# A change to a kernel

A Trainium2 kernel in raw Bass. Each change is traced through the code before it is run; then its result is given, and at the end why.

## The inputs

From the reference program:

~~~python
D_MODEL = 1024
BATCH = 1
SEQ = 256
DEPTH = 1
CHUNK = 64
N_PAST_CHUNKS = 8
BAND = (N_PAST_CHUNKS + 1) * CHUNK
ATT_HEADS = 8
ATT_HEAD_DIM = 64
ATT_WIDTH = ATT_HEADS * ATT_HEAD_DIM
MAX_REL = 256
N_REL = 2 * MAX_REL + 1
DN_HEADS = 4
DN_HEAD_DIM = 128
DN_WIDTH = DN_HEADS * DN_HEAD_DIM
CONV_K = 4
D_FF = 4 * D_MODEL
EPS = 1e-6
SPLITS = [ATT_WIDTH, 2 * ATT_WIDTH, 3 * ATT_WIDTH,
          3 * ATT_WIDTH + 3 * DN_WIDTH,
          3 * ATT_WIDTH + 4 * DN_WIDTH,
          3 * ATT_WIDTH + 4 * DN_WIDTH + DN_HEADS]
IN_COLS = 3 * ATT_WIDTH + 4 * DN_WIDTH + 2 * DN_HEADS
RET_HEADS = 4
RET_DK = 128
RET_DV = 256
RET_CHUNK = 128
DIFF_HEADS = 4
DIFF_DK = 128
DIFF_DV = 256
Q_BLOCK = 128
ROPE_THETA = 10000.0
N_GROUPS = 4
EXPERTS_PER_GROUP = 8
N_EXPERTS = 32
TOP_K = 2
D_EXPERT = 512
MOE_BLOCK = 128
RET_QK = 512
RET_V = 1024
DIFF_QK = 1024
DIFF_V = 1024
IN_OFFSETS = (512, 1024, 2048, 3072, 4096, 5120, 6144, 7168)
D_IN = 8192
_drawn_inputs = setup_inputs
def setup_inputs(seed=0):
    out = dict(first_inputs(seed))
    for name, value in second_inputs(seed + 1).items():
        if name != "x":
            out[name + "_2"] = value
    return out
def setup_inputs(seed=0):
    import zlib
    import numpy as np
    out = dict(_drawn_inputs(seed))
    spreads = {}
    factors = {'norm_mix_2': 4.327,
     'lam_k2_2': 7.211,
     'diff_norm_2': 8.0,
     'norm_ffn_2': 3.318,
     'b_router_group_2': 4.919,
     'b_router_expert_2': 6.381,
     'norm_final_2': 2.945}
    for name, (base, spread) in spreads.items():
        noise = np.random.default_rng([zlib.crc32(name.encode()), seed]).standard_normal(out[name].shape)
        drawn = base * np.exp(spread * noise) if base else spread * noise
        out[name] = __import__('jax').numpy.asarray(drawn.astype(out[name].dtype))
    for name, factor in factors.items():
        out[name] = (out[name] * factor).astype(out[name].dtype)
    return out
~~~

## The kernel

This version passes the check below. Parts that the changes do not touch are left out, as marked.

~~~python
import numpy as np
import concourse.bass as bass
from concourse import mybir
from contextlib import ExitStack
P = 128
T = 2
D = 1024
KT = D // P
WC = 512
SLOT = KT * WC
EPS = 1e-6
NEG = -1e30
AH, AD = 8, 64
NREL = 513
MAXREL = 256
DH, DD = 4, 128
C = 64
FF = 4096
RH, RK, RV = 4, 128, 256
E, EG, NG, DE = 32, 8, 4, 512
SL = 64
CAP = 64
NOVER = -(-(T * P - CAP) // SL)
LEVELS = [2, 4, 8, 16, 32]
THETA = 10000.0
NROWS = 18
LAMI = 0.8 - 0.6
CONST = {}
# ... lines 29 to 33 left out
    def put(name, a):
        a = np.asarray(a, np.float32).reshape(P, -1)
        CONST[name] = (sum(x.shape[1] for x in parts), a.shape[1])
        parts.append(a)
# ... lines 38 to 61 left out
COLS = [("c", 8), ("mix", 8), ("attout", 4), ("dnout", 1), ("ffn", 8), ("nmix", 8), ("nffn", 8),
        ("dnorm", 2), ("bada", 48), ("qg", 1), ("kg", 1), ("lam", 4)]
def program(nc, g, out):
    fp32, fp32r, i32 = mybir.dt.float32, mybir.dt.float32r, mybir.dt.int32
    ALU, ACT, AX = mybir.AluOpType, mybir.ActivationFunctionType, mybir.AxisListType
    ctx = ExitStack()
    with ctx:
        base_of = {}
        def sb(name, n, dt=fp32):
            base_of[name] = -(-nc.sbuf_base // 32) * 32
            return ctx.enter_context(nc.sbuf_tensor(name, [P, n], dt))
        ncon = g["const"].shape[1]
        NR = 4
        ring = sb("ring", NR * SLOT)
        con = sb("con", ncon)
        X = sb("X", T * D)
# ... lines 78 to 86 left out
        NA = 26780
        arena = sb("arena", NA)
        def rounded(name, n, at=0):
            return nc.alloc_sbuf_tensor_at(f"{name}_r{at}", [P, n], fp32r, offset=base_of[name] + 4 * at)
        ringR, actR, tokR = rounded("ring", NR * SLOT), rounded("actT", KT * T * P), rounded("tok", T * D)
        banks = [ctx.enter_context(nc.psum_tensor(f"bank{i}", [P, 512], fp32)) for i in range(8)]
        def K(name):
            o, n = CONST[name]
            return con[:, o:o + n]
        ident, ones, flip = K("ident"), K("ones"), K("flip")
# ... lines 97 to 100 left out
        NCOL = o
        def col(name, i=0, n=1):
            return colA[:, colat[name] + i:colat[name] + i + n]
        at = {"n": 0}
        def sm(n):
            at["n"] += n
            assert at["n"] <= 464
            return small[:, at["n"] - n:at["n"]]
        def ar(o, n):
            assert o + n <= NA, (o, n)
            return arena[:, o:o + n]
        X3 = X[:, :].rearrange("p (t d) -> p t d", t=T)
        tok3 = tok[:, :].rearrange("p (t d) -> p t d", t=T)
        aT = actT[:, :].rearrange("p (k n) -> p k n", k=KT)
        def slot(i):
            return ring[:, (i % NR) * SLOT:(i % NR + 1) * SLOT]
# ... lines 117 to 120 left out
        DQ, DK, DV = ar(4096, 1024), ar(5120, 1024), ar(6144, 1024)
        R0 = 7168
        CW = T * P + 3
# ... lines 124 to 133 left out
        KB, KBE, KTL, QD = [ar(R0 + 1024 * i, 1024) for i in range(4)]
        kT, kbT, qT, qdT = [ar(R0 + 4096 + 1024 * i, 1024) for i in range(4)]
        ET, AT, MT, DI, DT, YY, AM, VAL, KC, VN = [ar(R0 + 8192 + 1024 * i, 1024) for i in range(10)]
        ST = ar(R0 + 18432, 512)
# ... lines 138 to 144 left out
        NH = 3
# ... lines 146 to 152 left out
        KZ = ar(18432, 512)
        sT = ar(18944, 1024)
        KV = ar(19968, 1024)
# ... lines 156 to 164 left out
        xg = ar(2048, 512)
        gex2, hid = ar(2560, 256), ar(2816, 256)
        hidT = ar(3072, 256)
        Pm = ar(3328, T * SL)
        PwD = [ar(3456 + 256 * i, 256) for i in range(2)]
        RW = ar(4832, 4 * (E + 1))
        cur = ar(4968, 4)
        sel = ar(4976, 64)
        flagf = ar(5040, 2)
        PT = [[ar(5100 + 256 * (2 * i + j), 256) for j in range(2)] for i in range(2)]
        ysb = ar(6124, 512)
        cnt = ar(6640, 32)
        ZT = [ar(6680, 256)] * 2
# ... lines 178 to 180 left out
        XS = 9216
# ... lines 182 to 190 left out
        EPSC = sm(1)
# ... lines 192 to 196 left out
        names = """x_in rows_in const_in vec_in bias_in pos_in wr_in fin_in ff2_used
# ... lines 198 to 204 left out
                 rank_req sel_ready rw_ready w_high w_rest half_used t_high t_rest p_ready moe_exp moe_hid moe_zero y_sum flag_ready
                 over_go over_w over_p over_x over_xg over_g over_e over_a over_t over_te over_d over_y over_sc""".split()
        S = {n: ctx.enter_context(nc.semaphore(n)) for n in names}
        w_in = [ctx.enter_context(nc.semaphore(f"w_in{i}")) for i in range(NR)]
        wx_in = [ctx.enter_context(nc.semaphore(f"wx_in{i}")) for i in range(2)]
        full = [ctx.enter_context(nc.semaphore(f"bank_full{i}")) for i in range(8)]
        read = [ctx.enter_context(nc.semaphore(f"bank_read{i}")) for i in range(8)]
# ... lines 212 to 217 left out
        NW = len(order)
# ... lines 219 to 222 left out
        def weights(kind, c):
            s = slot(place[(kind, c)])
            return s.rearrange("p (k n) -> p k n", k=4 if kind == "ff2" else KT)
# ... lines 226 to 229 left out
        def by_columns(kind, c):
            return kind == "ff1" or (kind == "win" and c in (3, 4, 5))
        by_rows = [x for x in halves if not by_columns(*x[:2]) and x[2] == 0]
        def half(i, src=ring):
            kind, c, h = halves[i]
            o = place[(kind, c)] % NR * SLOT
            s = src[:, o:o + SLOT]
            hi = (high1 if i < F1 else high)[i % NH]
            if by_columns(kind, c):
                return v3(s, KT)[:, :, h * 256:(h + 1) * 256], v3(hi, KT)
            return v3(s[:, h * 2048:(h + 1) * 2048], 2), v3(hi, 2)
        def wait_used(eng, i):
            kind, c, h = halves[i]
            if by_columns(kind, c):
                wait_full(eng, f"z{2 * c + h}" if kind == "ff1" else f"dp{c - 3}_{h}")
            elif h == 0:
                eng.wait_ge(S["half_used"], by_rows.index((kind, c, h)) + 1)
            elif kind == "ff2" and c < 7:
                eng.wait_ge(S["ff2_used"], c + 1)
            else:
                wait_full(eng, last_job[place[(kind, c)]])
        SPLIT_T = {"n1T": 0, "n2T": 1, "n3T": 2}
        def mslot(s):
            return slot(s) if s < NR else xslots[s - NR]
        def moe_in(s, it):
            return (w_in[s], 16 * (NW // NR + 1) + 16 * it) if s < NR else (wx_in[s - NR], 16 + 16 * it)
        BX, BG, BH, BO = range(4)
        last_job = {}
        uses, where, base = [0] * 8, {}, [0] * 8
        def job(name):
            b = sum(uses) % 8
            uses[b] += 1
            where[name] = (b, uses[b])
            return where[name]
        def wait_full(eng, name):
            b, u = where[name]
            eng.wait_ge(full[b], u)
            return banks[b]
        def wait_read(eng, name):
            b, u = where[name]
            eng.wait_ge(read[b], u)
        def done(ins, name):
            ins.then_inc(read[where[name][0]], 1)
        def bc(ap, n):
            return ap.unsqueeze(2).to_broadcast([P, ap.shape[1], n])
        def bm(ap, k):
            return ap.unsqueeze(1).to_broadcast([P, k, ap.shape[1]])
        def v3(ap, k):
            return ap.rearrange("p (k n) -> p k n", k=k)
        block = ctx.enter_context(nc.Block())
        @block.tensor
        def _(pe):
            mm = nc.tensor.matmul
            def begin(name):
                b, u = job(name)
                if u > 1:
                    pe.wait_ge(read[b], u - 1)
                return banks[b]
            def end(ins, name):
                ins.then_inc(full[where[name][0]], 1)
            def need(kind, c):
                n = place[(kind, c)]
                pe.wait_ge(w_in[n % NR], 16 * (n // NR + 1))
                return weights(kind, c)
            def transposes(name, src):
                for j in range(4):
                    bk = begin(f"{name}{j}")
                    for k in range(2):
                        for t in range(T):
                            i = nc.tensor.transpose(bk[:, (2 * k + t) * P:(2 * k + t + 1) * P],
                                                    src[:, t, (2 * j + k) * P:(2 * j + k + 1) * P], ident)
                    end(i, f"{name}{j}")
            def wait_actT(name):
                for j in range(4):
                    wait_read(pe, f"{name}{j}")
            def tok_product(kind, c, name, cols=WC):
                w = need(kind, c)
                for t in range(T):
                    bk = begin(f"{name}{t}")
                    for k in range(KT):
                        i = mm(bk[:, 0:cols], aT[:, k, t * P:(t + 1) * P], w[:, k, 0:cols], start=(k == 0), stop=(k == KT - 1))
                    end(i, f"{name}{t}")
                last_job[place[(kind, c)]] = f"{name}1"
# ... lines 313 to 327 left out
            def mm3(o, l, r, start, stop):
                mm(o, l[0], r[0], start=start, stop=False)
                mm(o, l[0], r[1], start=False, stop=False)
                return mm(o, l[1], r[0], start=False, stop=stop)
            def wait_split(kind, c, h):
                pe.wait_ge(S["w_rest"], hat[(kind, c, h)] + 1)
                rest, hi = half(hat[(kind, c, h)], ringR)
                return hi, rest
# ... lines 336 to 592 left out
            ROPE = {0: 0, 1: 1, 6: 2, 7: 3, 8: 4, 9: 5}
            def rope_transposes(x):
                for t in range(T):
                    pe.wait_ge(S["rope_out"], 2 * x + t + 1)
                    n = f"rT{x}{t}"
                    bk = begin(n)
                    for h in range(RH):
                        i = nc.tensor.transpose(bk[:, h * P:(h + 1) * P],
                                                ropeO[:, t * 512 + h * P:t * 512 + (h + 1) * P], ident)
                    end(i, n)
# ... lines 603 to 718 left out
            for b in range(8):
                pe.wait_ge(read[b], base[b])
            for t in range(T):
                for hh in range(2):
                    wait_read(pe, f"hb{t}{hh}")
            pe.wait_ge(S["moe_zero"], 1)
            def gather():
                for k in range(KT):
                    for t in range(T):
                        i = mm(banks[BX][:, k * SL:(k + 1) * SL], tok3[:, t, k * P:(k + 1) * P],
                               Pm[:, t * SL:(t + 1) * SL], start=(t == 0), stop=(t == 1))
                return i
            def gate_up(wg, wu):
                for m, w in ((0, wg), (1, wu)):
                    for k in range(KT):
                        for hf in range(2):
                            i = mm(banks[BG][hf * SL:(hf + 1) * SL, m * 256:(m + 1) * 256], xg[:, k * SL:(k + 1) * SL],
                                   w[:, k, hf * 256:(hf + 1) * 256], start=(k == 0), stop=(k == KT - 1))
                return i
            def turn(pw):
                for j in range(2):
                    nc.tensor.transpose(banks[BH][:, j * P:(j + 1) * P], hid[:, j * P:(j + 1) * P], ident)
                for t in range(T):
                    i = nc.tensor.transpose(banks[BH][:, 256 + t * P:256 + (t + 1) * P], pw[:, t * P:(t + 1) * P], ident)
                return i
            def down(wd):
                for f in range(4):
                    o = (f % 2) * P + (f // 2) * SL
                    for hf in range(2):
                        i = mm(banks[BO][hf * SL:(hf + 1) * SL, :], hidT[:, o:o + SL], wd[:, f, hf * 512:(hf + 1) * 512],
                               start=(f == 0), stop=(f == 3))
                return i
            def scatter(pt, start=False, stop=False):
                for j in range(4):
                    t, hh = j // 2, j % 2
                    i = mm(banks[4 + j][:, :], pt[hh][:, t * P:(t + 1) * P], ysb, start=start, stop=stop,
                           skip_group_check=True)
                return i
            scatter(PT[1], start=True)
            pe.wait_ge(S["p_ready"], 1)
            gather().then_inc(full[BX], 1)
            with pe.Fori(0, E // 2) as it:
                for u in range(2):
                    e = 2 * it + u
                    pe.wait_ge(*moe_in(3 * u, it))
                    pe.wait_ge(*moe_in(3 * u + 1, it))
                    pe.wait_ge(read[BX], base[BX] + 2 * it + (u + 1))
                    pe.wait_ge(S["moe_hid"], 2 * it + (u + 1))
                    gate_up(v3(mslot(3 * u), KT), v3(mslot(3 * u + 1), KT)).then_inc(full[BG], 1)
                    pe.wait_ge(S["p_ready"], 2 * it + (u + 2))
                    gather().then_inc(full[BX], 1)
                    pe.wait_ge(S["moe_hid"], 2 * it + (u + 2))
                    pe.wait_ge(read[BO], base[BO] + 2 * it + u)
                    pe.wait_ge(read[BH], base[BH] + 2 * it + u)
                    turn(PwD[u]).then_inc(full[BH], 1)
                    scatter(PT[1 - u])
                    pe.wait_ge(*moe_in(3 * u + 2, it))
                    pe.wait_ge(read[BH], base[BH] + 2 * it + (u + 1))
                    down(v3(mslot(3 * u + 2), 4)).then_inc(full[BO], 1)
            pe.wait_ge(read[BO], base[BO] + E)
            scatter(PT[1]).then_inc(S["over_go"], 1)
            pe.wait_ge(S["flag_ready"], 1)
            over = pe.value_load(flagi[0:1, 0:1], min_val=0, max_val=1)
            with pe.If(over > 0):
                with pe.Fori(0, E) as e:
                    pe.wait_ge(S["over_w"], 48 * e + 48)
                    for k in range(NOVER):
                        n = NOVER * e + (k + 1)
                        pe.wait_ge(S["over_p"], n)
                        gather().then_inc(S["over_x"], 1)
                        pe.wait_ge(S["over_xg"], n)
                        gate_up(v3(mslot(0), KT), v3(mslot(1), KT)).then_inc(S["over_g"], 1)
                        pe.wait_ge(S["over_a"], n)
                        turn(PwD[0]).then_inc(S["over_t"], 1)
                        pe.wait_ge(S["over_te"], n)
                        down(v3(mslot(2), 4)).then_inc(S["over_d"], 1)
                        pe.wait_ge(S["over_y"], n)
                        i = scatter(PT[0])
                        i.then_inc(S["over_sc"], 1)
            pe.wait_ge(S["flag_ready"], 1)
            scatter(ZT, stop=True).then_inc(S["y_sum"], 1)
        steps = {"dve_step": 0, "act_step": 0, "pool_step": 0}
        def chain(eng, ins, name):
            steps[name] += 1
            ins.then_inc(S[name], 1)
            eng.wait_ge(S[name], steps[name])
        GAIN = {"n1T": lambda k: (col("mix", k), None),
# ... lines 806 to 813 left out
        def _(act):
            A = nc.scalar.activation
            def step(ins):
                chain(act, ins, "act_step")
            def copy(o, i):
                return A(o, i, ACT.Copy)
            def rows(name, src, i=0):
                r = colat[name] + i
                act.dma_start(rowsA[r:r + src.shape[0], 0:src.shape[1]], src).then_inc(S["rows_in"], 16)
# ... lines 823 to 834 left out
            def inv_rms(o, i, n, width):
                step(A(lnv[:, 0:n], i, ACT.Ln, scale=1.0 / width, bias=EPSC))
                return A(o, lnv[:, 0:n], ACT.Exp, scale=-0.5)
            def norm(name, sem=None, counts=()):
                for t in range(T):
                    if sem:
                        act.wait_ge(S[sem], counts[t])
                    step(A(tok3[:, t, :], X3[:, t, :], ACT.Square, accum_out=ss[:, t:t + 1]))
                inv_rms(rstd, ss, T, D).then_inc(S[f"{name}_rs"], 1)
# ... lines 844 to 865 left out
            def t_high(j):
                A(aH[:, 2 * j:2 * j + 2, :], aT[:, 2 * j:2 * j + 2, :], ACT.Copy).then_inc(S["t_high"], 1)
            def w_high(i):
                kind, c, h = halves[i]
                n = place[(kind, c)]
                if h == 0:
                    act.wait_ge(w_in[n % NR], 16 * (n // NR + 1))
                if i >= NH:
                    wait_used(act, i - NH)
                w, hi = half(i)
                A(hi, w, ACT.Copy).then_inc(S["w_high"], 1)
# ... lines 877 to 907 left out
            def mod_row(n):
                for _ in range(n):
                    c = mods[0]
                    mods[0] += 1
                    bk = wait_full(act, f"mod{c}")
                    done(copy(mrow[:, c * P:(c + 1) * P], bk[:, 0:P]), f"mod{c}")
# ... lines 914 to 1010 left out
            def rope_evac(x):
                for t in range(T):
                    bk = wait_full(act, f"rT{x}{t}")
                    done(copy(qkT2[:, x, :, t * P:(t + 1) * P], v3(bk[:, :], 4)), f"rT{x}{t}")
            ROPE = {0: 0, 1: 1, 6: 2, 7: 3, 8: 4, 9: 5}
# ... lines 1016 to 1081 left out
            for t in range(T):
                for hh in range(2):
                    bk = wait_full(act, f"hb{t}{hh}")
                    done(copy(tok3[:, t, hh * 512:(hh + 1) * 512], bk[:, :]), f"hb{t}{hh}")
            act.wait_ge(S["moe_zero"], 1)
            def out_turned(pt):
                copy(hidT, banks[BH][:, 0:256])
                copy(pt[0][0:SL, :], banks[BH][0:SL, 256:512])
                return copy(pt[1][SL:P, :], banks[BH][SL:P, 256:512])
            act.wait_ge(full[BX], base[BX] + 1)
            copy(xg, banks[BX][:, :]).then_inc(read[BX], 1)
            with act.Fori(0, E // 2) as it:
                for u in range(2):
                    act.wait_ge(full[BG], base[BG] + 2 * it + (u + 1))
                    act.wait_ge(S["moe_hid"], 2 * it + (u + 1))
                    A(gex2, banks[BG][:, 0:256], ACT.Sigmoid).then_inc(S["moe_exp"], 1)
                    act.wait_ge(full[BX], base[BX] + 2 * it + (u + 2))
                    copy(xg, banks[BX][:, :]).then_inc(read[BX], 1)
                    act.wait_ge(full[BH], base[BH] + 2 * it + (u + 1))
                    act.wait_ge(full[BO], base[BO] + 2 * it + u)
                    out_turned(PT[u]).then_inc(read[BH], 1)
                    act.wait_ge(full[BO], base[BO] + 2 * it + (u + 1))
                    copy(ysb, banks[BO][:, :]).then_inc(read[BO], 1)
            act.wait_ge(S["flag_ready"], 1)
            over = act.value_load(flagi[0:1, 0:1], min_val=0, max_val=1)
            with act.If(over > 0):
                with act.Fori(0, E) as e:
                    for k in range(NOVER):
                        n = NOVER * e + (k + 1)
                        act.wait_ge(S["over_x"], n)
                        copy(xg, banks[BX][:, :]).then_inc(S["over_xg"], 1)
                        act.wait_ge(S["over_g"], n)
                        A(gex2, banks[BG][:, 0:256], ACT.Sigmoid).then_inc(S["over_e"], 1)
                        act.wait_ge(S["over_t"], n)
                        out_turned(PT[0]).then_inc(S["over_te"], 1)
                        act.wait_ge(S["over_d"], n)
                        copy(ysb, banks[BO][:, :]).then_inc(S["over_y"], 1)
            act.wait_ge(S["y_done"], 1)
            norm("n5")
            act.wait_ge(S["out_done"], 1)
            for t in range(T):
                act.dma_start(out[0, t * P:(t + 1) * P, :], tok3[:, t, :]).then_inc(S["store"], 16)
            act.wait_ge(S["store"], 16 * T)
        @block.vector
        def _(dve):
            V = nc.vector
            TS, TT, STT = V.tensor_scalar, V.tensor_tensor, V.scalar_tensor_tensor
            def step(ins):
                chain(dve, ins, "dve_step")
            def tt(o, a, b, op):
                step(TT(o, a, b, op))
            def norm_tok(name):
                dve.wait_ge(S[f"{name}_rs"], 1)
                for t in range(T):
                    TS(tok3[:, t, :], X3[:, t, :], rstd[:, t:t + 1], None, ALU.mult).then_inc(S[f"{name}_tok"], 1)
# ... lines 1137 to 1155 left out
            def w_rest(i):
                dve.wait_ge(S["w_high"], i + 1)
                w, hi = half(i)
                TT(half(i, ringR)[0], w, hi.bitcast(fp32), ALU.subtract).then_inc(S["w_rest"], 1)
# ... lines 1160 to 1358 left out
            def add_x(name, c, t, sem):
                bk = wait_full(dve, name)
                xs = X3[:, t, c * 512:(c + 1) * 512]
                TT(xs, bk[:, :], xs, ALU.add).then_inc(S[sem], 1)
                return bk
# ... lines 1364 to 1387 left out
            ROPE = {0: 0, 1: 1, 6: 2, 7: 3, 8: 4, 9: 5}
# ... lines 1389 to 1437 left out
            def head_norm(i):
                tt(sq2, tok[:, :], tok[:, :], ALU.mult)
                V.tensor_reduce(n_ss[:, 0:8], v3(sq2, 8), AX.X, ALU.add).then_inc(S["head_ss"], 1)
                dve.wait_ge(S["head_rs"], i + 1)
# ... lines 1442 to 1515 left out
            G, EL = l2[:, :, 0:4], l2[:, :, 4:36]
# ... lines 1517 to 1531 left out
            def first_best(h, m):
                step(V.tensor_reduce(m, v3(mel, 2), AX.X, ALU.max))
                tt(h, v3(mel, 2), bc(m, E), ALU.is_equal)
                tt(h, h, bm(K("prio"), 2), ALU.mult)
                step(V.tensor_reduce(gm, h, AX.X, ALU.max))
                tt(h, h, bc(gm, E), ALU.is_equal)
# ... lines 1538 to 1547 left out
            tt(w2, w1, e2, ALU.mult)
            TT(v3(sel, 2), h1, h2, ALU.add).then_inc(S["sel_ready"], 1)
            dve.wait_ge(S["sel_ready"], 1)
            tt(h1, h1, bc(w1, E), ALU.mult)
            tt(h2, h2, bc(w2, E), ALU.mult)
# ... lines 1553 to 1555 left out
            for b in (PT[0][0], PT[0][1], PT[1][0], PT[1][1], ysb, ZT[0]):
                step(V.memset(b, 0.0))
            dve.sem_inc(S["moe_zero"], 1)
# ... lines 1559 to 1564 left out
            step(TS(flagf[:, 0:1], flagf[:, 0:1], float(CAP), None, ALU.is_gt))
            V.tensor_copy(flagi[:, 0:1], flagf[:, 0:1]).then_inc(S["flag_ready"], 1)
            def place_slots(pw, sem):
                for t in range(T):
                    TS(Pm[:, t * SL:(t + 1) * SL], iota, cur[:, t:t + 1], None, ALU.is_equal)
                for t in range(T):
                    for j in range(2):
                        o = (2 * t + j) * SL
                        i = TS(pw[:, o:o + SL], iota, cur[:, t:t + 1], cur[:, 2 + t:3 + t], ALU.is_equal, ALU.mult)
                i.then_inc(sem, 1)
            def silu_mult(link, sem):
                link(TT(gex2, banks[BG][:, 0:256], gex2, ALU.mult))
                TT(hid, banks[BG][:, 256:512], gex2, ALU.mult).then_inc(sem, 1)
            iota = K("iota")[:, 0:SL]
            step(V.tensor_copy(cur, RW[:, 0:4]))
            place_slots(PwD[0], S["p_ready"])
            dve.sem_inc(S["moe_hid"], 1)
            with dve.Fori(0, E // 2) as it:
                for u in range(2):
                    local = [0]
                    def link(ins):
                        local[0] += 1
                        ins.then_inc(S["hid_step"], 1)
                        dve.wait_ge(S["hid_step"], 4 * it + (2 * u + local[0]))
                    dve.wait_ge(full[BX], base[BX] + 2 * it + (u + 1))
                    dve.wait_ge(S["p_ready"], 2 * it + (u + 1))
                    dve.wait_ge(full[BH], base[BH] + 2 * it + u)
                    link(TS(cur, RW[:, bass.ds(8 * it + 4 * (u + 1), 4)], 1.0, None, ALU.mult))
                    place_slots(PwD[1 - u], S["p_ready"])
                    dve.wait_ge(S["moe_exp"], 2 * it + (u + 1))
                    silu_mult(link, S["moe_hid"])
                    dve.wait_ge(S["moe_hid"], 2 * it + (u + 2))
            over = dve.value_load(flagi[0:1, 0:1], min_val=0, max_val=1)
            with dve.If(over > 0):
                dve.wait_ge(S["over_go"], 1)
                with dve.Fori(0, E) as e:
                    for k in range(NOVER):
                        local = [0]
                        def link(ins):
                            local[0] += 1
                            ins.then_inc(S["over_step"], 1)
                            dve.wait_ge(S["over_step"], 3 * NOVER * e + (3 * k + local[0]))
                        if k:
                            dve.wait_ge(S["over_sc"], NOVER * e + k)
                        link(TS(cur, RW[:, bass.ds(4 * e, 4)], 1.0, None, ALU.mult))
                        link(TS(cur[:, 0:2], cur[:, 0:2], -float(CAP + SL * k), None, ALU.add))
                        place_slots(PwD[0], S["over_p"])
                        dve.wait_ge(S["over_e"], NOVER * e + (k + 1))
                        silu_mult(link, S["over_a"])
                        dve.wait_ge(S["over_a"], NOVER * e + (k + 1))
                    dve.wait_ge(S["over_sc"], NOVER * e + NOVER)
                    dve.sem_inc(S["over_go"], 1)
            dve.wait_ge(S["y_sum"], 1)
# ... lines 1618 to 1633 left out
            def row_in(dst, src, sem):
                pool.dma_start(dst, src.to_broadcast([P, src.shape[1]])).then_inc(S[sem], 16)
# ... lines 1636 to 1668 left out
        def _(sp):
            def src_of(kind, c):
                w = wsrc[kind][0]
                if kind == "ff2":
                    return w[c * 512:(c + 1) * 512, :].rearrange("(k p) n -> p k n", p=P)
                cols = min(WC, w.shape[1] - c * WC)
                return w[:, c * WC:c * WC + cols].rearrange("(k p) n -> p k n", p=P)
            for t in range(T):
                sp.dma_start(X3[:, t, :], g["x"][0, t * P:(t + 1) * P, :]).then_inc(S["x_in"], 16)
            for n, (kind, c) in enumerate(order):
                if n == 1:
                    sp.wait_ge(S["x_in"], 32)
                    sp.wait_ge(S["const_in"], 16)
                    sp.wait_ge(S["rows_in"], 16 * NROWS)
                if n >= NR:
                    k0, c0 = order[n - NR]
                    if k0 == "ff2" and c0 < 7:
                        sp.wait_ge(S["ff2_used"], c0 + 1)
                    else:
                        wait_full(sp, last_job[n - NR])
                src = src_of(kind, c)
                sp.dma_start(weights(kind, c)[:, :, 0:src.shape[2]], src).then_inc(w_in[n % NR], 16)
            exps = (g["w_exp_gate_2"][0], g["w_exp_up_2"][0], g["w_exp_down_2"][0])
            def expert_load(s, e):
                m = s % 3
                w = exps[m]
                src = w[bass.ds(e, 1), :, :].rearrange("o (k p) n -> p (o k) n", p=P)
                ins = sp.dma_start(v3(mslot(s), 4 if m == 2 else KT), src)
                ins.then_inc(w_in[s] if s < NR else wx_in[s - NR], 16)
            for s in range(6):
                if s < NR:
                    wait_full(sp, last_job[NW - NR + s])
                else:
                    sp.wait_ge(S["n4_tok"], 2)
                expert_load(s, s // 3)
            with sp.Fori(0, E // 2 - 1) as it:
                for s in range(6):
                    u, m = s // 3, s % 3
                    b = BO if m == 2 else BG
                    sp.wait_ge(full[b], base[b] + 2 * it + (u + 1))
                    expert_load(s, 2 * it + (u + 2))
            sp.wait_ge(S["flag_ready"], 1)
            over = sp.value_load(flagi[0:1, 0:1], min_val=0, max_val=1)
            with sp.If(over > 0):
                with sp.Fori(0, E) as e:
                    sp.wait_ge(S["over_go"], e + 1)
                    for m in range(3):
                        src = exps[m][bass.ds(e, 1), :, :].rearrange("o (k p) n -> p (o k) n", p=P)
                        sp.dma_start(v3(mslot(m), 4 if m == 2 else KT), src).then_inc(S["over_w"], 16)
_INS = ("x mix_norm_gain w_in att_q_gain att_k_gain rel_bias att_out_gain dn_conv_w dn_a_log dn_dt_bias dn_out_gain "
# ... lines 1719 to 1721 left out
def kernel(**inputs):
# ... lines 1723 to 1728 left out
    for name in _INS:
        a = _np.ascontiguousarray(inputs[name])
        arrays[f"in_{name}"] = a
        g[name] = nc.dram_tensor(f"in_{name}", a.shape, _mybir.dt.from_np(a.dtype), kind="ExternalInput").ap()
    a = constants()
    arrays["in_const"] = a
    g["const"] = nc.dram_tensor("in_const", a.shape, _mybir.dt.from_np(a.dtype), kind="ExternalInput").ap()
    out = nc.dram_tensor("out_0", (1, T * P, D), _mybir.dt.float32, kind="ExternalOutput").ap()
# ... lines 1737 to 1740 left out
~~~

## The check

Each version is built for the chip and then run in the instruction-level simulator with its race detector on. The run must end, and the outputs must be finite and agree with the reference within bounds. A version can fail by a data race, a semaphore race, a deadlock, NaN or inf, wrong values, a read of memory that it has not written, or a refusal by the build. The simulator fills memory that was never written with NaN and refuses most reads of bytes that still belong to an earlier tile. The race detector takes semaphore waits and drains, with what follows from them, as order. Queue order serves between TensorE's matmuls and transposes, except in the row-tile case below; on another engine it does not order a compute instruction's write after an earlier compute instruction's read, whatever the distance. It also counts as data races, when nothing orders them, two engines on one PSUM bank and 32-partition quadrant, reads included; two matmuls from different row tiles of one tiling mode into one bank and quadrant; and two Pool instructions in which different Q7 cores both read or both write the same 16 partitions, the cores being counted from each operand's start partition. A wait on an engine's compute instruction covers its earlier compute instructions. Most reads of SBUF or PSUM bytes last written under another tensor's name are refused, padding included.

## Change 1, to the kernel above

~~~diff
--- before.py
+++ after.py
@@ -162,19 +162,18 @@
         wr = ar(4096, 8 * 36).rearrange("p (k n) -> p k n", k=KT)
         lg, rt, rt2, rt3, rs8, Wt = [ar(4400 + 72 * i, 72) for i in range(6)]
         Wt = Wt[:, 0:64]
-        xg = ar(2048, 512)
-        gex2, hid = ar(2560, 256), ar(2816, 256)
-        hidT = ar(3072, 256)
-        Pm = ar(3328, T * SL)
-        PwD = [ar(3456 + 256 * i, 256) for i in range(2)]
-        RW = ar(4832, 4 * (E + 1))
-        cur = ar(4968, 4)
-        sel = ar(4976, 64)
-        flagf = ar(5040, 2)
-        PT = [[ar(5100 + 256 * (2 * i + j), 256) for j in range(2)] for i in range(2)]
-        ysb = ar(6124, 512)
-        cnt = ar(6640, 32)
-        ZT = [ar(6680, 256)] * 2
+        xg = ar(2048, 1024)
+        gex2, hid = ar(3072, 256), ar(3328, 256)
+        turned = ar(3584, 512)
+        hidT, PT = turned[:, 0:256], turned[:, 256:512]
+        RW = ar(4832, 4 * (E + 2))
+        cur = ar(4968, 16)
+        sel = ar(4984, 64)
+        flagf = ar(5048, 2)
+        cnt = ar(5052, 32)
+        Pm = ar(5088, T * P)
+        Pw = ar(5344, T * P)
+        ysb = [ar(5600 + 512 * i, 512) for i in range(2)]
         G2 = ar(7168, 1024)
         fing = ar(8192, 1024)
         scaled = ar(0, 2048)
@@ -202,8 +201,8 @@
                  z_relu z_done x2_new rope_out kz_done st_done g_exp head_ss head_rs r_tok p_max p_exp a_done
                  lam_prod lam_exp m_done diag x3_new router_req router_exp w_moe y_zero
                  wr_free fin_free out_done store hid_step over_step
-                 rank_req sel_ready rw_ready w_high w_rest half_used t_high t_rest p_ready moe_exp moe_hid moe_zero y_sum flag_ready
-                 over_go over_w over_p over_x over_xg over_g over_e over_a over_t over_te over_d over_y over_sc""".split()
+                 rank_req sel_ready rw_ready w_high w_rest half_used t_high t_rest p_ready moe_exp moe_hid moe_zero flag_ready
+                 hid_ready over_go over_w over_p over_x over_xg over_g over_e over_a over_t over_te over_d over_y over_sc""".split()
         S = {n: ctx.enter_context(nc.semaphore(n)) for n in names}
         w_in = [ctx.enter_context(nc.semaphore(f"w_in{i}")) for i in range(NR)]
         wx_in = [ctx.enter_context(nc.semaphore(f"wx_in{i}")) for i in range(2)]
@@ -722,24 +721,28 @@
                 for hh in range(2):
                     wait_read(pe, f"hb{t}{hh}")
             pe.wait_ge(S["moe_zero"], 1)
-            def gather():
-                for k in range(KT):
+            def gather(ks, n, at):
+                for k in ks:
                     for t in range(T):
-                        i = mm(banks[BX][:, k * SL:(k + 1) * SL], tok3[:, t, k * P:(k + 1) * P],
-                               Pm[:, t * SL:(t + 1) * SL], start=(t == 0), stop=(t == 1))
+                        i = mm(banks[BX][:, at * n:(at + 1) * n], tok3[:, t, k * P:(k + 1) * P],
+                               Pm[:, t * P:t * P + n], start=(t == 0), stop=(t == 1))
+                    at += 1
                 return i
-            def gate_up(wg, wu):
+            def gate_up(wg, wu, n, u):
                 for m, w in ((0, wg), (1, wu)):
                     for k in range(KT):
                         for hf in range(2):
-                            i = mm(banks[BG][hf * SL:(hf + 1) * SL, m * 256:(m + 1) * 256], xg[:, k * SL:(k + 1) * SL],
+                            i = mm(banks[BG][hf * SL:(hf + 1) * SL, m * 256:(m + 1) * 256],
+                                   xg[:, k * n + u * SL:k * n + (u + 1) * SL],
                                    w[:, k, hf * 256:(hf + 1) * 256], start=(k == 0), stop=(k == KT - 1))
                 return i
-            def turn(pw):
+            def turn_hid():
                 for j in range(2):
-                    nc.tensor.transpose(banks[BH][:, j * P:(j + 1) * P], hid[:, j * P:(j + 1) * P], ident)
-                for t in range(T):
-                    i = nc.tensor.transpose(banks[BH][:, 256 + t * P:256 + (t + 1) * P], pw[:, t * P:(t + 1) * P], ident)
+                    i = nc.tensor.transpose(banks[BH][:, j * P:(j + 1) * P], hid[:, j * P:(j + 1) * P], ident)
+                return i
+            def turn_weights():
+                for t in range(T):
+                    i = nc.tensor.transpose(banks[BH][:, 256 + t * P:256 + (t + 1) * P], Pw[:, t * P:(t + 1) * P], ident)
                 return i
             def down(wd):
                 for f in range(4):
@@ -748,35 +751,50 @@
                         i = mm(banks[BO][hf * SL:(hf + 1) * SL, :], hidT[:, o:o + SL], wd[:, f, hf * 512:(hf + 1) * 512],
                                start=(f == 0), stop=(f == 3))
                 return i
-            def scatter(pt, start=False, stop=False):
-                for j in range(4):
-                    t, hh = j // 2, j % 2
-                    i = mm(banks[4 + j][:, :], pt[hh][:, t * P:(t + 1) * P], ysb, start=start, stop=stop,
+            def scatter(t, start=False, stop=False):
+                for hh in range(2):
+                    i = mm(banks[4 + 2 * t + hh][:, :], PT[:, t * P:(t + 1) * P], ysb[hh], start=start, stop=stop,
                            skip_group_check=True)
                 return i
-            scatter(PT[1], start=True)
+            for t in range(T):
+                scatter(t, start=True)
             pe.wait_ge(S["p_ready"], 1)
-            gather().then_inc(full[BX], 1)
+            gather(range(4), P, 0).then_inc(full[BX], 1)
+            pe.wait_ge(read[BX], base[BX] + 1)
+            gather(range(4, 8), P, 0).then_inc(full[BX], 1)
             with pe.Fori(0, E // 2) as it:
-                for u in range(2):
-                    e = 2 * it + u
-                    pe.wait_ge(*moe_in(3 * u, it))
-                    pe.wait_ge(*moe_in(3 * u + 1, it))
-                    pe.wait_ge(read[BX], base[BX] + 2 * it + (u + 1))
-                    pe.wait_ge(S["moe_hid"], 2 * it + (u + 1))
-                    gate_up(v3(mslot(3 * u), KT), v3(mslot(3 * u + 1), KT)).then_inc(full[BG], 1)
-                    pe.wait_ge(S["p_ready"], 2 * it + (u + 2))
-                    gather().then_inc(full[BX], 1)
-                    pe.wait_ge(S["moe_hid"], 2 * it + (u + 2))
-                    pe.wait_ge(read[BO], base[BO] + 2 * it + u)
-                    pe.wait_ge(read[BH], base[BH] + 2 * it + u)
-                    turn(PwD[u]).then_inc(full[BH], 1)
-                    scatter(PT[1 - u])
-                    pe.wait_ge(*moe_in(3 * u + 2, it))
-                    pe.wait_ge(read[BH], base[BH] + 2 * it + (u + 1))
-                    down(v3(mslot(3 * u + 2), 4)).then_inc(full[BO], 1)
+                pe.wait_ge(*moe_in(0, it))
+                pe.wait_ge(*moe_in(1, it))
+                pe.wait_ge(read[BX], base[BX] + 2 * it + 2)
+                pe.wait_ge(S["moe_hid"], 2 * it + 1)
+                gate_up(v3(mslot(0), KT), v3(mslot(1), KT), P, 0).then_inc(full[BG], 1)
+                pe.wait_ge(read[BO], base[BO] + 2 * it)
+                pe.wait_ge(read[BH], base[BH] + it)
+                scatter(0)
+                pe.wait_ge(S["moe_hid"], 2 * it + 2)
+                turn_hid().then_inc(full[BH], 1)
+                scatter(1)
+                pe.wait_ge(*moe_in(2, it))
+                pe.wait_ge(S["hid_ready"], 2 * it + 1)
+                down(v3(mslot(2), 4)).then_inc(full[BO], 1)
+                pe.wait_ge(*moe_in(3, it))
+                pe.wait_ge(*moe_in(4, it))
+                gate_up(v3(mslot(3), KT), v3(mslot(4), KT), P, 1).then_inc(full[BG], 1)
+                pe.wait_ge(S["p_ready"], it + 2)
+                turn_weights()
+                gather(range(4), P, 0).then_inc(full[BX], 1)
+                pe.wait_ge(S["moe_hid"], 2 * it + 3)
+                turn_hid().then_inc(full[BH], 1)
+                pe.wait_ge(read[BX], base[BX] + 2 * it + 3)
+                gather(range(4, 8), P, 0).then_inc(full[BX], 1)
+                pe.wait_ge(*moe_in(5, it))
+                pe.wait_ge(S["hid_ready"], 2 * it + 2)
+                pe.wait_ge(read[BO], base[BO] + 2 * it + 1)
+                down(v3(mslot(5), 4)).then_inc(full[BO], 1)
             pe.wait_ge(read[BO], base[BO] + E)
-            scatter(PT[1]).then_inc(S["over_go"], 1)
+            pe.wait_ge(read[BH], base[BH] + E // 2)
+            scatter(0)
+            scatter(1).then_inc(S["over_go"], 1)
             pe.wait_ge(S["flag_ready"], 1)
             over = pe.value_load(flagi[0:1, 0:1], min_val=0, max_val=1)
             with pe.If(over > 0):
@@ -785,18 +803,17 @@
                     for k in range(NOVER):
                         n = NOVER * e + (k + 1)
                         pe.wait_ge(S["over_p"], n)
-                        gather().then_inc(S["over_x"], 1)
+                        gather(range(KT), SL, 0).then_inc(S["over_x"], 1)
                         pe.wait_ge(S["over_xg"], n)
-                        gate_up(v3(mslot(0), KT), v3(mslot(1), KT)).then_inc(S["over_g"], 1)
+                        gate_up(v3(mslot(0), KT), v3(mslot(1), KT), SL, 0).then_inc(S["over_g"], 1)
                         pe.wait_ge(S["over_a"], n)
-                        turn(PwD[0]).then_inc(S["over_t"], 1)
+                        turn_weights()
+                        turn_hid().then_inc(S["over_t"], 1)
                         pe.wait_ge(S["over_te"], n)
                         down(v3(mslot(2), 4)).then_inc(S["over_d"], 1)
                         pe.wait_ge(S["over_y"], n)
-                        i = scatter(PT[0])
-                        i.then_inc(S["over_sc"], 1)
-            pe.wait_ge(S["flag_ready"], 1)
-            scatter(ZT, stop=True).then_inc(S["y_sum"], 1)
+                        scatter(0)
+                        scatter(1).then_inc(S["over_sc"], 1)
         steps = {"dve_step": 0, "act_step": 0, "pool_step": 0}
         def chain(eng, ins, name):
             steps[name] += 1
@@ -1082,26 +1099,38 @@
             for t in range(T):
                 for hh in range(2):
                     bk = wait_full(act, f"hb{t}{hh}")
-                    done(copy(tok3[:, t, hh * 512:(hh + 1) * 512], bk[:, :]), f"hb{t}{hh}")
+                    by_row = tok3[:, t, :].rearrange("p (r k q) -> p k q r", r=KT, k=KT)
+                    done(copy(by_row[:, 4 * hh:4 * hh + 4], bk[:, :].rearrange("p (k q r) -> p k q r", k=4, r=KT)),
+                         f"hb{t}{hh}")
             act.wait_ge(S["moe_zero"], 1)
-            def out_turned(pt):
-                copy(hidT, banks[BH][:, 0:256])
-                copy(pt[0][0:SL, :], banks[BH][0:SL, 256:512])
-                return copy(pt[1][SL:P, :], banks[BH][SL:P, 256:512])
-            act.wait_ge(full[BX], base[BX] + 1)
-            copy(xg, banks[BX][:, :]).then_inc(read[BX], 1)
+            def y_halves(u):
+                for hf in range(2):
+                    i = copy(ysb[hf][u * SL:(u + 1) * SL, :], banks[BO][hf * SL:(hf + 1) * SL, :])
+                return i
+            for hf in range(2):
+                act.wait_ge(full[BX], base[BX] + hf + 1)
+                copy(xg[:, hf * 512:(hf + 1) * 512], banks[BX][:, :]).then_inc(read[BX], 1)
             with act.Fori(0, E // 2) as it:
-                for u in range(2):
-                    act.wait_ge(full[BG], base[BG] + 2 * it + (u + 1))
-                    act.wait_ge(S["moe_hid"], 2 * it + (u + 1))
-                    A(gex2, banks[BG][:, 0:256], ACT.Sigmoid).then_inc(S["moe_exp"], 1)
-                    act.wait_ge(full[BX], base[BX] + 2 * it + (u + 2))
-                    copy(xg, banks[BX][:, :]).then_inc(read[BX], 1)
-                    act.wait_ge(full[BH], base[BH] + 2 * it + (u + 1))
-                    act.wait_ge(full[BO], base[BO] + 2 * it + u)
-                    out_turned(PT[u]).then_inc(read[BH], 1)
-                    act.wait_ge(full[BO], base[BO] + 2 * it + (u + 1))
-                    copy(ysb, banks[BO][:, :]).then_inc(read[BO], 1)
+                act.wait_ge(full[BG], base[BG] + 2 * it + 1)
+                act.wait_ge(S["moe_hid"], 2 * it + 1)
+                A(gex2, banks[BG][:, 0:256], ACT.Sigmoid).then_inc(S["moe_exp"], 1)
+                act.wait_ge(full[BH], base[BH] + 2 * it + 1)
+                act.wait_ge(full[BO], base[BO] + 2 * it)
+                copy(hidT, banks[BH][:, 0:256]).then_inc(S["hid_ready"], 1)
+                act.wait_ge(full[BO], base[BO] + 2 * it + 1)
+                y_halves(0).then_inc(read[BO], 1)
+                act.wait_ge(full[BG], base[BG] + 2 * it + 2)
+                act.wait_ge(S["moe_hid"], 2 * it + 2)
+                A(gex2, banks[BG][:, 0:256], ACT.Sigmoid).then_inc(S["moe_exp"], 1)
+                act.wait_ge(full[BX], base[BX] + 2 * it + 3)
+                copy(xg[:, 0:512], banks[BX][:, :]).then_inc(read[BX], 1)
+                act.wait_ge(full[BH], base[BH] + 2 * it + 2)
+                copy(hidT, banks[BH][:, 0:256]).then_inc(S["hid_ready"], 1)
+                copy(PT, banks[BH][:, 256:512]).then_inc(read[BH], 1)
+                act.wait_ge(full[BX], base[BX] + 2 * it + 4)
+                copy(xg[:, 512:1024], banks[BX][:, :]).then_inc(read[BX], 1)
+                act.wait_ge(full[BO], base[BO] + 2 * it + 2)
+                y_halves(1).then_inc(read[BO], 1)
             act.wait_ge(S["flag_ready"], 1)
             over = act.value_load(flagi[0:1, 0:1], min_val=0, max_val=1)
             with act.If(over > 0):
@@ -1109,13 +1138,13 @@
                     for k in range(NOVER):
                         n = NOVER * e + (k + 1)
                         act.wait_ge(S["over_x"], n)
-                        copy(xg, banks[BX][:, :]).then_inc(S["over_xg"], 1)
+                        copy(xg[:, 0:512], banks[BX][:, :]).then_inc(S["over_xg"], 1)
                         act.wait_ge(S["over_g"], n)
                         A(gex2, banks[BG][:, 0:256], ACT.Sigmoid).then_inc(S["over_e"], 1)
                         act.wait_ge(S["over_t"], n)
-                        out_turned(PT[0]).then_inc(S["over_te"], 1)
+                        copy(turned, banks[BH][:, :]).then_inc(S["over_te"], 1)
                         act.wait_ge(S["over_d"], n)
-                        copy(ysb, banks[BO][:, :]).then_inc(S["over_y"], 1)
+                        y_halves(0).then_inc(S["over_y"], 1)
             act.wait_ge(S["y_done"], 1)
             norm("n5")
             act.wait_ge(S["out_done"], 1)
@@ -1553,7 +1582,7 @@
             step(V.memset(RW, -1.0))
             RW3 = RW.rearrange("p (e c) -> p c e", c=4)
             tt(RW3[:, 2:4, 0:E], h2, h1, ALU.add)
-            for b in (PT[0][0], PT[0][1], PT[1][0], PT[1][1], ysb, ZT[0]):
+            for b in (PT, ysb[0], ysb[1]):
                 step(V.memset(b, 0.0))
             dve.sem_inc(S["moe_zero"], 1)
             bk = wait_full(dve, "rank")
@@ -1564,39 +1593,47 @@
             step(V.tensor_reduce(flagf[:, 0:1], cnt, AX.X, ALU.max))
             step(TS(flagf[:, 0:1], flagf[:, 0:1], float(CAP), None, ALU.is_gt))
             V.tensor_copy(flagi[:, 0:1], flagf[:, 0:1]).then_inc(S["flag_ready"], 1)
-            def place_slots(pw, sem):
-                for t in range(T):
-                    TS(Pm[:, t * SL:(t + 1) * SL], iota, cur[:, t:t + 1], None, ALU.is_equal)
-                for t in range(T):
-                    for j in range(2):
-                        o = (2 * t + j) * SL
-                        i = TS(pw[:, o:o + SL], iota, cur[:, t:t + 1], cur[:, 2 + t:3 + t], ALU.is_equal, ALU.mult)
-                i.then_inc(sem, 1)
+            def one_hot(at, u):
+                for t in range(T):
+                    i = TS(Pm[:, t * P + u * SL:t * P + (u + 1) * SL], iota, cur[:, at + t:at + t + 1], None, ALU.is_equal)
+                return i
+            def weighted(at, u):
+                for t in range(T):
+                    i = TS(Pw[:, t * P + u * SL:t * P + (u + 1) * SL], iota, cur[:, at + t:at + t + 1],
+                           cur[:, at + 2 + t:at + 3 + t], ALU.is_equal, ALU.mult)
+                return i
             def silu_mult(link, sem):
                 link(TT(gex2, banks[BG][:, 0:256], gex2, ALU.mult))
                 TT(hid, banks[BG][:, 256:512], gex2, ALU.mult).then_inc(sem, 1)
             iota = K("iota")[:, 0:SL]
-            step(V.tensor_copy(cur, RW[:, 0:4]))
-            place_slots(PwD[0], S["p_ready"])
+            step(V.tensor_copy(cur, RW[:, 0:16]))
+            one_hot(0, 0)
+            one_hot(4, 1).then_inc(S["p_ready"], 1)
             dve.sem_inc(S["moe_hid"], 1)
             with dve.Fori(0, E // 2) as it:
-                for u in range(2):
-                    local = [0]
-                    def link(ins):
-                        local[0] += 1
-                        ins.then_inc(S["hid_step"], 1)
-                        dve.wait_ge(S["hid_step"], 4 * it + (2 * u + local[0]))
-                    dve.wait_ge(full[BX], base[BX] + 2 * it + (u + 1))
-                    dve.wait_ge(S["p_ready"], 2 * it + (u + 1))
-                    dve.wait_ge(full[BH], base[BH] + 2 * it + u)
-                    link(TS(cur, RW[:, bass.ds(8 * it + 4 * (u + 1), 4)], 1.0, None, ALU.mult))
-                    place_slots(PwD[1 - u], S["p_ready"])
-                    dve.wait_ge(S["moe_exp"], 2 * it + (u + 1))
-                    silu_mult(link, S["moe_hid"])
-                    dve.wait_ge(S["moe_hid"], 2 * it + (u + 2))
+                local = [0]
+                def link(ins):
+                    local[0] += 1
+                    ins.then_inc(S["hid_step"], 1)
+                    dve.wait_ge(S["hid_step"], 3 * it + local[0])
+                dve.wait_ge(full[BX], base[BX] + 2 * it + 2)
+                dve.wait_ge(full[BH], base[BH] + 2 * it)
+                link(TS(cur, RW[:, bass.ds(8 * it, 16)], 1.0, None, ALU.mult))
+                weighted(0, 0)
+                weighted(4, 1)
+                one_hot(8, 0)
+                one_hot(12, 1).then_inc(S["p_ready"], 1)
+                dve.wait_ge(S["moe_exp"], 2 * it + 1)
+                silu_mult(link, S["moe_hid"])
+                dve.wait_ge(S["moe_exp"], 2 * it + 2)
+                dve.wait_ge(full[BH], base[BH] + 2 * it + 1)
+                silu_mult(link, S["moe_hid"])
+                dve.wait_ge(S["moe_hid"], 2 * it + 3)
             over = dve.value_load(flagi[0:1, 0:1], min_val=0, max_val=1)
             with dve.If(over > 0):
                 dve.wait_ge(S["over_go"], 1)
+                for b in (Pw, ysb[0][SL:P, :], ysb[1][SL:P, :]):
+                    step(V.memset(b, 0.0))
                 with dve.Fori(0, E) as e:
                     for k in range(NOVER):
                         local = [0]
@@ -1606,15 +1643,16 @@
                             dve.wait_ge(S["over_step"], 3 * NOVER * e + (3 * k + local[0]))
                         if k:
                             dve.wait_ge(S["over_sc"], NOVER * e + k)
-                        link(TS(cur, RW[:, bass.ds(4 * e, 4)], 1.0, None, ALU.mult))
+                        link(TS(cur[:, 0:4], RW[:, bass.ds(4 * e, 4)], 1.0, None, ALU.mult))
                         link(TS(cur[:, 0:2], cur[:, 0:2], -float(CAP + SL * k), None, ALU.add))
-                        place_slots(PwD[0], S["over_p"])
+                        one_hot(0, 0)
+                        weighted(0, 0).then_inc(S["over_p"], 1)
                         dve.wait_ge(S["over_e"], NOVER * e + (k + 1))
                         silu_mult(link, S["over_a"])
                         dve.wait_ge(S["over_a"], NOVER * e + (k + 1))
                     dve.wait_ge(S["over_sc"], NOVER * e + NOVER)
                     dve.sem_inc(S["over_go"], 1)
-            dve.wait_ge(S["y_sum"], 1)
+            dve.wait_ge(S["over_go"], 1)
             for t in range(T):
                 for hh in range(2):
                     ys = scaled[:, t * 1024 + hh * 512:t * 1024 + (hh + 1) * 512]
@@ -1689,11 +1727,14 @@
                 src = src_of(kind, c)
                 sp.dma_start(weights(kind, c)[:, :, 0:src.shape[2]], src).then_inc(w_in[n % NR], 16)
             exps = (g["w_exp_gate_2"][0], g["w_exp_up_2"][0], g["w_exp_down_2"][0])
+            def expert_rows(s, e, m):
+                w = exps[m][bass.ds(e, 1), :, :]
+                if m == 2:
+                    return sp.dma_start(v3(mslot(s), 4), w.rearrange("o (k p) n -> p (o k) n", p=P))
+                return sp.dma_start(mslot(s), w.rearrange("o (p k) n -> p (o k n)", p=P))
             def expert_load(s, e):
                 m = s % 3
-                w = exps[m]
-                src = w[bass.ds(e, 1), :, :].rearrange("o (k p) n -> p (o k) n", p=P)
-                ins = sp.dma_start(v3(mslot(s), 4 if m == 2 else KT), src)
+                ins = expert_rows(s, e, m)
                 ins.then_inc(w_in[s] if s < NR else wx_in[s - NR], 16)
             for s in range(6):
                 if s < NR:
@@ -1713,8 +1754,7 @@
                 with sp.Fori(0, E) as e:
                     sp.wait_ge(S["over_go"], e + 1)
                     for m in range(3):
-                        src = exps[m][bass.ds(e, 1), :, :].rearrange("o (k p) n -> p (o k) n", p=P)
-                        sp.dma_start(v3(mslot(m), 4 if m == 2 else KT), src).then_inc(S["over_w"], 16)
+                        expert_rows(m, e, m).then_inc(S["over_w"], 16)
 _INS = ("x mix_norm_gain w_in att_q_gain att_k_gain rel_bias att_out_gain dn_conv_w dn_a_log dn_dt_bias dn_out_gain "
         "w_out ffn_norm_gain w_ff1 w_ff2 c_2 positions_2 w_ada_2 b_ada_2 norm_mix_2 w_in_2 w_ret_o_2 w_diff_o_2 "
         "lam_q1_2 lam_k1_2 lam_q2_2 lam_k2_2 diff_norm_2 w_out_2 norm_ffn_2 w_router_group_2 b_router_group_2 "
~~~

### Trace

1. The diff in order.
 - Arena: `xg` 1024 wide at 2048, `turned` 3584..4096 (`hidT`, `PT`), `RW` 136 wide, `cur` 16, new `Pm`, `Pw`, two `ysb`; `PwD` and `ZT` go.
 - Semaphores: `y_sum` out, `hid_ready` in.
 - PE: `gather` by ranges, `gate_up` by width and half, `turn` split in two, `scatter` per t, loop body paired, overflow body, closing `scatter(ZT, stop=True)` removed.
 - ACT: permuted `hb` copy into `tok3`, `y_halves`, new loop, overflow body.
 - DVE: memset list, `one_hot`/`weighted`, loop with three links, three `step(V.memset(...))` inside the overflow `If`, last wait now on `over_go`.
 - SP: expert rows loaded as `(p k)` for gate and up.

2. Layout. `RW` 4832..4968, `cur` ..4984, `sel` ..5048, `flagf` ..5050, `cnt` 5052..5084, `Pm` 5088..5344, `Pw` ..5600, `ysb` ..6624, below `G2` at 7168. `wr` is 4096..4384, and the six router buffers end at 4832. The printed live ranges do not collide. `RW[:, bass.ds(8 * it, 16)]` at it=15 covers 120..136, the exact width, and the pad of experts 32 and 33 holds the -1 of `step(V.memset(RW, -1.0))`.

3. Does the row order agree? `by_row` puts source column 128k+8q+r at 128r+16k+q, so chunk r, lane p holds d=8p+r. The load `o (p k) n -> p (o k n)` puts row 8p+k in lane p, block k. `gather` writes chunk k and `gate_up` uses `w[:, k]`, so the contraction matches. The down product keeps `(k p)`, matching `hidT` offsets.

4. Prologue. `PT`, `ysb[0]` and `ysb[1]` are zeroed before `moe_zero`; both starting scatters read zeros with `start=True`. `one_hot(0, 0)` and `one_hot(4, 1)` fill all 256 columns of `Pm` before `p_ready` 1. BX is filled, copied (`read[BX]` +1), filled again, copied (+2), and `xg` is then whole.

5. Trip it=0. PE has BX reads 2 and `moe_hid` 1 (a `sem_inc`), runs `gate_up`, BG 1. ACT gives `moe_exp` 1, DVE gives `moe_hid` 2, PE turns, BH 1, ACT gives `hid_ready` 1, PE down, BO 1, ACT `y_halves(0)`. Second `gate_up` gives BG 2; `p_ready` 2 comes from DVE, which needed only BX 2 and BH 0. `turn_weights` and the half gather give BX 3, ACT copies. DVE makes `moe_hid` 3, PE turns, BH 2, ACT copies `hidT` and `PT`. The second gather waits BX read 3, gives BX 4; down waits BO read 1, gives BO 2. No cycle. At it=7 the same counts stand at BX 17/18, BH 15/16 and `p_ready` 9; at it=15 at BX 33/34, BH 31/32, `p_ready` 17.

6. Is `cur` overwritten while old reads are open, since the `p_ready` wait left DVE? The DVE wait on BX 2it+2 follows gathers that PE issued after `p_ready` it+1, and that increment is on the last `one_hot`. The order is carried through PE. `Pw` is covered by BH 2it, whose second turn follows `turn_weights`.

7. Other reuse. `ysb` rows are rewritten after BO 2it+1 or 2it+2, increments later on PE than both scatters of the trip. `PT` is rewritten after BH 2it+2, also later than `scatter(1)`. `xg[:, 0:512]` is rewritten after BX 2it+3, which follows the second `gate_up`. Second `turn_hid` writes BH after `hid_ready` 2it+1. BG's second fill follows `moe_hid` 2it+2, after both readers. `gex2` and `hid` are ordered by `moe_hid` and BH. Bank conflicts close here. Scatter banks 4 to 7 are apart from 0 to 3.

8. Links: one `cur`, two from `silu_mult`, so `3 * it + local[0]` is right. `y_halves` shifts 64-row blocks between starts 0 and 64; each has its own start partition.

9. Removing `stop=True`: the Trainium skill's PSUM page says `last_mm` has no observable effect, so the sums stand. DVE waits `over_go` 1, set on the final `scatter(1)`; in the overflow case it already waited for `over_sc` of the last expert. Both precede the reads of banks 4 to 7.

10. The overflow branch starts with `for b in (Pw, ysb[0][SL:P, :], ysb[1][SL:P, :]): step(V.memset(b, 0.0))`. Buffers: PE's `over_go` covers their last readers. Now the counter. `step` calls `chain`, which does `steps[name] += 1` in Python while the program is built, then `ins.then_inc(S[name], 1)` and `eng.wait_ge(S[name], steps[name])`. Say the count is N before the `If`. Building the branch always makes it N+3. On the chip the three increments occur only if `over > 0`.

11. What follows when the flag is 0? `dve_step` stays at N. The first later `step` or `tt` on DVE waits for N+4 after its own increment makes N+1. Nothing printed elsewhere increments `dve_step`, so it would wait for ever; `y_done` would not come, nor `out_done`. The dynamic loops show the contrast: their links use `hid_step` and `over_step`, counted with the loop index, and no other `step` stands in an `If`.

12. Does a `step` follow? The code after `ys = scaled[...]` is left out (1618 to 1633). What is printed is that `ys` is a separate buffer for a scaled bank, to be added later to X. A value written and then read on DVE needs a wait: the Trainium skill's VectorE page says the DRAIN does not make a same-engine read-after-write safe. The usual printed forms for that wait are `step` and `tt`, though a dedicated semaphore would escape it.

13. Is the flag 0? `flagf` is the largest of the counts compared with `CAP` 64. With 256 tokens, two experts each and 32 experts, the mean is 16 per expert; one expert above 64 needs strong bias. The scaled router biases make that possible, not known. If the branch is taken, the counter matches and the body's order (`over_p`, `over_xg`, `over_a`, `over_te`, `over_y`, `over_sc`) is complete: `Pw`'s second halves are zero, and `turned` is written whole.

14. Weighing. The main loop, the permutation and the bank order close. The one fault found is a build-time step count raised inside a runtime branch; with no overflow, the next chained DVE instruction is expected to wait for three increments that never come. It rests on left-out lines using the chain and on the branch being skipped, both likely. The forecast is a hang.

Verdict before the run: it deadlocks (chance of passing: 33 in 100).

### Result

The version deadlocked.

~~~text
DeadlockException: Deadlock detected!
simulate(): machine quiescent with 18 timeline(s) still parked — deadlock:
  core 0 I-5611: parked on SemWait { wait: SyncWait { sync_type: semaphore, id: 124, ant_name: Some("y_done"), wait_mode: sem_ge_imm, wait_value: Some(1), wait_reg: None }, receive_overhead_ns: 8 }
  core 0 I-7033: parked on SemWait { wait: SyncWait { sync_type: semaphore, id: 109, ant_name: Some("dve_step"), wait_mode: sem_ge_imm, wait_value: Some(239), wait_reg: None }, receive_overhead_ns: 7 }
[cut]
~~~

## Trying a fix

Steps 10 and 11 found it: I-7033 is parked on `dve_step` for 239, the N+4 of step 11 if it is the first chained instruction after the branch, so N would be 235. I-5611 waits for `y_done` 1 behind it. The message is cut after these two timelines.

~~~diff
--- before.py
+++ after.py
@@ -1633,6 +1633,7 @@
             with dve.If(over > 0):
                 dve.wait_ge(S["over_go"], 1)
-                for b in (Pw, ysb[0][SL:P, :], ysb[1][SL:P, :]):
-                    step(V.memset(b, 0.0))
+                for n, b in enumerate((Pw, ysb[0][SL:P, :], ysb[1][SL:P, :])):
+                    V.memset(b, 0.0).then_inc(S["hid_step"], 1)
+                    dve.wait_ge(S["hid_step"], 3 * (E // 2) + (n + 1))
                 with dve.Fori(0, E) as e:
                     for k in range(NOVER):
~~~

`hid_step` stands at 48 after the 16 trips, and the branch waits for 49, 50 and 51; no printed line uses it later. `dve_step` is then raised outside the branch only, so its waits match whether or not the branch runs. The hang shows that the main loop ended. What remains is wrong values that the hang hid, in the reordered banks or the permuted rows, or a race or wrong values in the left-out tail; steps 3 to 9 make that unlikely. Chance of passing: 84 in 100.

The patched version passed the check.

The run confirms that the hang is gone and that no second fault shows with the branch skipped. The patch cures the fault and gives up nothing of the change. With the flag 0 the memsets and the waits for 49, 50 and 51 did not run, so no run tested them. That 239 belongs to the first chained instruction after the branch rests on left-out lines. The patched version was not run on a chip.

## Why change 1 failed

The rule comes from `chain` in the code: a count raised in Python while the program is built includes every increment that the code writes, whichever branch the chip takes. Before the change the printed overflow body on DVE held no `step` or `tt`, only links on `over_step` whose targets come from the loop indices. A chip would hang as well: the Trainium skill's page on debugging hangs lists unsatisfiable semaphore waits as a cause.

The trace in hindsight. The forecast was right. Steps 10 and 11 decided it, with the count N+3 against N. Step 7's "later on PE than both scatters of the trip" holds, since the first `down` follows `scatter(1)`. Step 12 rested on left-out lines for the existence of a later chained instruction, and step 13 left open whether the flag is 0; the first run shows that such an instruction exists and that the branch was skipped. Step 10's claim that the overflow buffers are covered was tested by neither run.

To carry over. When an instruction moves into or is added to a runtime branch, check whether its semaphore target is counted in Python at build time and also used after the branch; such a count includes increments that a skipped branch never makes.
